# A change to a kernel

A Trainium2 kernel in raw Bass. Each change is traced through the code before it is run; then its result is given, and at the end why.

## The inputs

From the reference program:

~~~python
D_MODEL = 2048
BATCH = 1
SEQ = 512
DEPTH = 1
DEC_BATCH = 1
DEC_SEQ = 32
PAST_LEN = 256
CHUNK = 64
EPS = 1e-6
D_CONV = D_MODEL // 2
CONV_WIDTH = 31
CONV_STATE = CONV_WIDTH - 1
N_HEADS = 8
D_HEAD = 64
D_VHEAD = 2 * D_HEAD
D_ATTN = N_HEADS * D_VHEAD
ROPE_THETA = 10000.0
Q_BLOCK = 128
NEG_INF = -1e30
PEER_HEADS = 8
PEER_NKEYS = 128
PEER_EXPERTS = PEER_NKEYS * PEER_NKEYS
PEER_DKEY = 128
PEER_TOPK = 16
PEER_BLOCK = 128
OFF_GLU_A = 0
OFF_GLU_B = OFF_GLU_A + D_CONV
OFF_Q = OFF_GLU_B + D_CONV
OFF_K = OFF_Q + N_HEADS * 2 * D_HEAD
OFF_V = OFF_K + N_HEADS * 2 * D_HEAD
OFF_GATE_C = OFF_V + D_ATTN
OFF_GATE_A = OFF_GATE_C + D_MODEL
D_IN_PROJ = OFF_GATE_A + D_MODEL
kernel_name = "hybrid_conformer_diffattn_peer_stream_step"
_drawn_inputs = setup_inputs
def setup_inputs(seed: int = 0) -> dict:
    key = jax.random.key(seed)
    ks = jax.random.split(key, 32)
    nrm = jax.random.normal
    f = jnp.float32
    L = DEPTH
    return {
        'x_prompt': nrm(ks[0], (BATCH, SEQ, D_MODEL), f),
        'x_sample': nrm(ks[1], (DEC_BATCH, DEC_SEQ, D_MODEL), f),
        'cache_attn_k': nrm(ks[2], (L, DEC_BATCH, PAST_LEN, N_HEADS, 2, D_HEAD), f),
        'cache_attn_v': nrm(ks[3], (L, DEC_BATCH, PAST_LEN, N_HEADS, D_VHEAD), f),
        'state_conv': nrm(ks[4], (L, DEC_BATCH, CONV_STATE, D_CONV), f) * 0.5,
        'norm1_g': 1.0 + 0.02 * nrm(ks[5], (L, D_MODEL), f),
        'w_in': nrm(ks[6], (L, D_MODEL, D_IN_PROJ), f) * D_MODEL ** -0.5,
        'conv_dw_w': nrm(ks[7], (L, CONV_WIDTH, D_CONV), f) * CONV_WIDTH ** -0.5,
        'conv_dw_b': 0.02 * nrm(ks[8], (L, D_CONV), f),
        'conv_ln_g': 1.0 + 0.02 * nrm(ks[9], (L, D_CONV), f),
        'conv_ln_b': 0.02 * nrm(ks[10], (L, D_CONV), f),
        'w_conv_out': nrm(ks[11], (L, D_CONV, D_MODEL), f) * D_CONV ** -0.5,
        'q_norm_g': 1.0 + 0.02 * nrm(ks[12], (L, D_HEAD), f),
        'k_norm_g': 1.0 + 0.02 * nrm(ks[13], (L, D_HEAD), f),
        'lambda_q1': 0.1 * nrm(ks[14], (L, D_HEAD), f),
        'lambda_k1': 0.1 * nrm(ks[15], (L, D_HEAD), f),
        'lambda_q2': 0.1 * nrm(ks[16], (L, D_HEAD), f),
        'lambda_k2': 0.1 * nrm(ks[17], (L, D_HEAD), f),
        'subln_g': 1.0 + 0.02 * nrm(ks[18], (L, D_VHEAD), f),
        'w_attn_out': nrm(ks[19], (L, D_ATTN, D_MODEL), f) * D_ATTN ** -0.5,
        'w_out': nrm(ks[20], (L, D_MODEL, D_MODEL), f) * D_MODEL ** -0.5,
        'norm2_g': 1.0 + 0.02 * nrm(ks[21], (L, D_MODEL), f),
        'peer_wq': nrm(ks[22], (L, D_MODEL, PEER_HEADS * PEER_DKEY), f) * D_MODEL ** -0.5,
        'peer_k1': nrm(ks[23], (L, PEER_NKEYS, PEER_DKEY // 2), f) * (PEER_DKEY // 2) ** -0.5,
        'peer_k2': nrm(ks[24], (L, PEER_NKEYS, PEER_DKEY // 2), f) * (PEER_DKEY // 2) ** -0.5,
        'peer_u': nrm(ks[25], (L, PEER_EXPERTS, D_MODEL), f) * D_MODEL ** -0.5,
        'peer_v': nrm(ks[26], (L, PEER_EXPERTS, D_MODEL), f) * 0.5,
    }
def setup_inputs(seed=0):
    import zlib
    import numpy as np
    out = dict(_drawn_inputs(seed))
    spreads = {}
    factors = {'conv_ln_g': 7.93,
     'conv_ln_b': 8.538,
     'lambda_q1': 3.953,
     'subln_g': 2.691,
     'q_norm_g': 2.923,
     'k_norm_g': 2.78,
     'norm2_g': 2.754}
    for name, (base, spread) in spreads.items():
        noise = np.random.default_rng([zlib.crc32(name.encode()), seed]).standard_normal(out[name].shape)
        drawn = base * np.exp(spread * noise) if base else spread * noise
        out[name] = __import__('jax').numpy.asarray(drawn.astype(out[name].dtype))
    for name, factor in factors.items():
        out[name] = (out[name] * factor).astype(out[name].dtype)
    return out
~~~

## The kernel

This version passes the check below. Parts that the changes do not touch are left out, as marked.

~~~python
import numpy as np
import concourse.bass as bass
from concourse import mybir
from concourse.alu_op_type import AluOpType as ALU
from contextlib import ExitStack
F32 = mybir.dt.float32
F32R = mybir.dt.float32r
U32 = mybir.dt.uint32
ACT = mybir.ActivationFunctionType
AX = mybir.AxisListType
P = 128
TP, TS = 512, 32
T = TP + TS
HT = T // 2
PAST = 256
DM = 2048
NH = 8
DH = 64
KD = DM // P
KC = 8
TAPS = 31
HIST = TAPS - 1
CHUNK = 64
EPS = 1e-6
LAM0 = 0.8 - 0.6
TOPK = 16
NKEY = 128
UNITW = 2048
NZ, NA, NC_, NO, NQ, NU, NV = 72, 8, 8, 16, 8, 128, 128
U_ATT = NZ
U_OUT = NZ + NA + NC_
U_PQ = U_OUT + NO
U_PU = U_PQ + NQ
U_PV = U_PU + NU
UNITS = U_PV + NV
ZPH = 9
QT = TP // P
STEPS = QT + 1
GRP = 8
NGRP = NKEY // GRP
GB = 16
NGB = T // GB
TOPK_UNITS = 6
TT = 5
LN_PIECE = 4
C_COS, C_SIN, C_ID, C_BLK, C_PERM, C_ONES, C_NEG, C_END = np.cumsum([0, TP, TP, P, P, P, P, 64]).tolist()
L_IOTA, L_IOTA16, L_BLK16, L_END = np.cumsum([0, P, 16, P]).tolist()
# ... lines 48 to 51 left out
    def __init__(self, sem):
        self.sem, self.base, self.n, self.trip = sem, 0, 0, None
    def by(self, ins, k=1):
        self.n += k
        return ins.then_inc(self.sem, k)
    def value(self):
        return self.base + self.n
    def loop(self, i, per):
        self.outer = self.base + self.n
        self.base, self.n, self.trip = i * per + self.outer, 0, per
    def endloop(self, rounds):
        assert self.n == self.trip, (self.n, self.trip)
        self.base, self.n = self.outer + rounds * self.trip, 0
def build(nc, w_all, x_t, consts, late, params, lams, keys_t, past_k, past_v, hist,
          y_t, k_t, v_n, cst_p, cst_s):
    ctx = ExitStack()
    with ctx:
# ... lines 69 to 71 left out
            def __init__(self, at, size):
                self.at, self.end = at, at + size
            def take(self, name, shape, dt=F32):
                n = int(np.prod(shape[1:])) * 4
                assert self.at + n <= self.end, (name, self.at + n - self.end)
                t = nc.alloc_sbuf_tensor_at(name, shape, dt, offset=self.at)
                self.at += (n + 31) // 32 * 32
                return t
        BIG = 2 * KD * T * 4
        HALF = BIG // 2
        X0, Y0 = base, base + BIG
# ... lines 83 to 92 left out
        MT = misc.at
        MEND = top
# ... lines 95 to 116 left out
        rs1 = az.take("rs1", [P, T])
        xs = Area(Y0, HALF).take("xs", [P, KD, T])
        a0 = Area(Y0 + HALF, HALF)
        xsq = a0.take("xsq", [P, 2, T])
        xsum = a0.take("xsum", [P, T])
        lam_sb = a0.take("lam_sb", [P, 4, DH])
        am = Area(X0, BIG)
        c_hi = am.take("c_hi", [P, KC, T], F32R)
        c_lo = am.take("c_lo", [P, KC, T], F32R)
# ... lines 126 to 151 left out
        e_t = ag.take("e_t", [P, T])
# ... lines 153 to 156 left out
        late_sb = ag.take("late_sb", [P, L_END])
        GO = ag.at
# ... lines 159 to 169 left out
        ssub = ak.take("ssub", [P, NH * TOPK])
        isel = ak.take("isel", [P, 2, NH * TOPK])
        aw = Area(GO, Y0 + BIG - GO)
        g_st = aw.take("g_st", [P, 2, NKEY, GB])
        oh2 = aw.take("oh2", [P, 8, NKEY], F32R)
        oh1h = aw.take("oh1h", [P, 8, NKEY], F32R)
        oh1l = aw.take("oh1l", [P, 8, NKEY], F32R)
        av = Area(X0, BIG)
        wt_hi = av.take("wt_hi", [P, 2, GRP, T], F32R)
        wt_lo = av.take("wt_lo", [P, 2, GRP, T], F32R)
        avy = Area(Y0, BIG)
        acc = avy.take("acc", [P, KD, T])
        a_st = avy.take("a_st", [P, GRP, T])
        gl_st = avy.take("gl_st", [P, NGB, GRP, GB])
        pair = [ctx.enter_context(nc.psum_tensor(f"pair{i}", [P, 2, 512], F32)) for i in range(2)]
        S = ctx.enter_context(nc.psum_tensor("S", [P, 2, 512], F32))
        TO = ctx.enter_context(nc.psum_tensor("TO", [P, 2, 512], F32))
        PV = [p[:, :, 0:HT] for p in pair]
        SV, TOV = S[:, :, 0:HT], TO[:, :, 0:HT]
        def two(ap):
            return ap.rearrange("p (a b) -> p a b", a=2)
        gate_scr = nc.dram_tensor("gate_scr", (2 * KD, P, T), F32, kind="Internal").ap()
        x2_scr = nc.dram_tensor("x2_scr", (KD, P, T), F32, kind="Internal").ap()
        a_scr = nc.dram_tensor("a_scr", (NKEY, P, T), F32, kind="Internal").ap()
        g_scr = nc.dram_tensor("g_scr", (NGB, P, NKEY, GB), F32, kind="Internal").ap()
        def sem(name):
            return ctx.enter_context(nc.semaphore(name))
        w_loaded = [sem("w_loaded0"), sem("w_loaded1")]
        hi_ready, lo_ready = sem("hi_ready"), sem("lo_ready")
        unit_done = sem("unit_done")
        tile_done = sem("tile_done")
        dve_step, act_step = sem("dve_step"), sem("act_step")
        const_loaded, late_loaded = sem("const_loaded"), sem("late_loaded")
        x_loaded = [sem(f"x_loaded{i}") for i in range(4)]
        xsq_added = sem("xsq_added")
        xhi_ready, xlo_ready, lam_ready, u_zeroed = sem("xhi_ready"), sem("xlo_ready"), sem("lam_ready"), sem("u_zeroed")
        zb_full, z_taken = sem("zb_full"), sem("z_taken")
        sq_ready, stat_ready, std_ready = sem("sq_ready"), sem("stat_ready"), sem("std_ready")
# ... lines 208 to 220 left out
        x2_ready, x2_stored, h2_ready = sem("x2_ready"), [sem("x2_stored0"), sem("x2_stored1")], sem("h2_ready")
# ... lines 222 to 224 left out
        a_stored = [sem("a_stored0"), sem("a_stored1")]
        scores_ready, scores_taken, chosen, chosen_t, chosen_taken = (
            sem("scores_ready"), sem("scores_taken"), sem("chosen"), sem("chosen_t"), sem("chosen_taken"))
        gsum_ready = sem("gsum_ready")
        oh_ready, grp_done, grp_taken = sem("oh_ready"), sem("grp_done"), sem("grp_taken")
        g_stored = [sem("g_stored0"), sem("g_stored1")]
        acc_loaded, al_loaded, gl_loaded, w_prepped = sem("acc_loaded"), sem("al_loaded"), sem("gl_loaded"), sem("w_prepped")
        acc_added, y_stored = sem("acc_added"), sem("y_stored")
        block = ctx.enter_context(nc.Block())
        @block.sync
        def _(sp):
            def load_w(pairno, slot):
                sp.dma_start(raw[:, slot, :], w_all[bass.ds(pairno * 2 + slot, 1)].rearrange("a p n -> p (a n)"))\
                    .then_inc(w_loaded[slot], 16)
            for s in (av_ready, conv_done, cstate_stored, norm_done, v_stored, tr_ready, exp_done, k_stored, sc_ready,
                      o_ready, at_ready, *gate_stored, *a_stored, *g_stored, *x2_stored):
                sp.sem_inc(s, 1)
            for i in range(4):
                sp.dma_start(xs[:, 4 * i:4 * i + 4, :], x_t[:, 4 * i:4 * i + 4, :]).then_inc(x_loaded[i], 16)
                if i in (0, 1):
                    load_w(0, i)
            def z_loads(hp, last):
                for r in range(2):
                    h = hp * 2 + r
                    for i in range(ZPH):
                        n = r * ZPH + i
                        sp.wait_ge(lo_ready, hp * (2 * ZPH) + (n + 1))
                        load_w(hp * ZPH + (n // 2 + 1), n % 2)
                        if i == 1:
                            sp.wait_ge(av_ready, h * STEPS + 1)
                            sp.dma_start(pk[:, :], past_k[bass.ds(h, 1)].rearrange("a p n -> p (a n)"))\
                                .then_inc(past_loaded, 16)
                            sp.wait_ge(cstate_stored, h * 32 + 1)
                            sp.dma_start(pv[:, :, :], past_v[bass.ds(h, 1)].rearrange("a p b n -> p (a b) n"))\
                                .then_inc(past_loaded, 16)
                        if i == 2:
                            sp.wait_ge(conv_done, h + 1)
                            sp.dma_start(u[:, HIST + TP:HIST + TP + HIST],
                                         hist[bass.ds(h, 1)].rearrange("a p n -> p (a n)")).then_inc(hist_loaded, 16)
                        if i == 5:
                            sp.wait_ge(norm_done, h * 3 + 2 + 1)
                            sp.dma_start(k_t[bass.ds(h, 1)].rearrange("a p n -> p (a n)"), kn_t[:, :])\
                                .then_inc(k_stored, 16)
                            sp.wait_ge(v_ready, h + 1)
                            sp.dma_start(v_n[0:TP, bass.ds(h, 1), :].rearrange("(b p) a n -> p b (a n)", p=P), v_tok[:, :, :])\
                                .then_inc(v_stored, 16)
                            sp.dma_start(v_n[TP:T, bass.ds(h, 1), :].rearrange("p a n -> p (a n)"), v_smp[0:TS, :])\
                                .then_inc(v_stored, 16)
                        if i == 7:
                            sp.wait_ge(glu_ready, h + 1)
                            sp.dma_start(cst_p[bass.ds(h, 1)].rearrange("a p n -> p (a n)"), u[:, TP:TP + HIST])\
                                .then_inc(cstate_stored, 16)
                            o = HIST + TP + TS
                            sp.dma_start(cst_s[bass.ds(h, 1)].rearrange("a p n -> p (a n)"), u[:, o:o + HIST])\
                                .then_inc(cstate_stored, 16)
# ... lines 280 to 287 left out
            def merge_loads(v, gate0, tile0):
                for n in range(2):
                    sp.wait_ge(lo_ready, v * 2 + (n + 1 + NZ + tile0 // 2))
                    load_w(v + ((NZ + tile0 // 2) // 2 + 1), n)
                    for k in range(2):
                        ct = v * 4 + (2 * n + k)
                        sp.wait_ge(m_taken, ct + (tile0 + 1))
                        sp.dma_start(gt[:, k, :], gate_scr[bass.ds(ct + gate0, 1)].rearrange("a p n -> p (a n)"))\
                            .then_inc(gt_loaded[k], 16)
# ... lines 297 to 301 left out
            with sp.Fori(0, NO // 2) as v:
                for n in range(2):
                    sp.wait_ge(lo_ready, v * 2 + (n + 1 + U_OUT))
                    load_w(v + (U_OUT // 2 + 1), n)
                    sp.wait_ge(x2_ready, v * 2 + (n + 1))
                    sp.dma_start(xt[:, n, :], x_t[:, bass.ds(v * 2 + n, 1), :].rearrange("p a n -> p (a n)"))\
                        .then_inc(xt_loaded[n], 16)
            sp.wait_ge(unit_done, NZ + NO)
            sp.dma_start(ksb[:, :], keys_t).then_inc(late_loaded, 16)
            sp.dma_start(late_sb[:, :], late).then_inc(late_loaded, 16)
            with sp.Fori(0, (NQ + NU) // 2) as v:
                for n in range(2):
                    sp.wait_ge(lo_ready, v * 2 + (n + 1 + U_PQ))
                    load_w(v + (U_PQ // 2 + 1), n)
            for s in a_stored:
                sp.wait_ge(s, 16 * NU // 2 + 1)
            for s in g_stored:
                sp.wait_ge(s, 16 * NGB // 2 + 1)
            for s in x2_stored:
                sp.wait_ge(s, 16 * KD // 2 + 1)
            sp.wait_ge(oh_ready, NGB * 4)
            sp.wait_ge(grp_done, 2 + NGB * 4)
            def load_ag(g):
                sp.dma_start(a_st[:, :, :], a_scr[bass.ds(g * GRP, GRP)].rearrange("c p n -> p c n")).then_inc(al_loaded, 16)
                sp.dma_start(gl_st[:, :, :, :].rearrange("p b c n -> p b (c n)"),
                             g_scr[:, :, bass.ds(g * GRP, GRP), :].rearrange("b p c n -> p b (c n)"))\
                    .then_inc(gl_loaded, 16)
            load_ag(0)
            sp.dma_start(acc[:, :, :], x2_scr.rearrange("c p n -> p c n")).then_inc(acc_loaded, 16)
            sp.wait_ge(w_prepped, GRP)
            load_ag(1)
            with sp.Fori(0, NGRP - 2) as g:
                for n in range(GRP):
                    sp.wait_ge(lo_ready, g * GRP + (n + 1 + U_PV))
                    load_w(g * (GRP // 2) + (U_PV // 2 + 1 + n // 2), n % 2)
                sp.wait_ge(w_prepped, g * GRP + 2 * GRP)
                load_ag(g + 2)
            for n in range(2 * GRP - 2):
                sp.wait_ge(lo_ready, (NGRP - 2) * GRP + n + 1 + U_PV)
                load_w((NGRP - 2) * (GRP // 2) + U_PV // 2 + 1 + n // 2, n % 2)
            for d in range(KD):
# ... lines 343 to 347 left out
        def _(pool):
            pool.memset(u[:, 0:HIST], 0.0).then_inc(u_zeroed, 1)
            def lo(w, slot):
                pool.wait_ge(hi_ready, w + 1)
                pool.tensor_tensor(w_lo[:, slot, :], raw[:, slot, :], w_hi[:, slot, :].bitcast(F32), ALU.subtract)\
                    .then_inc(lo_ready, 1)
            with pool.Fori(0, U_PU // 2 + 1) as v:
                for n in range(2):
                    lo(v * 2 + n, n)
            pool.wait_ge(rs2_ready, 1)
            with pool.Fori(0, NU // 2) as v:
                for n in range(2):
                    pool.wait_ge(ab_full, v * 2 + (n + 1 + 2))
                    pool.tensor_tensor(ab[:, n, :], ab[:, n, :], rs2[:, :], ALU.mult).then_inc(ab_scaled, 1)
                    lo(v * 2 + (n + U_PU + 2), n)
            with pool.Fori(0, NV // 2 - 1) as v:
# ... lines 364 to 366 left out
        def _(act):
            own = Count(act_step)
            for dst, src in ((cst, consts), (par, params)):
                act.dma_start(dst[:, :], src).then_inc(const_loaded, 16)
            act.dma_start(lam_sb[:, :, :], lams).then_inc(const_loaded, 16)
            act.sem_inc(ab_full, 2)
            def hi(pairno, slot):
                act.wait_ge(w_loaded[slot], pairno * 16 + 16)
                act.activation(w_hi[:, slot, :], raw[:, slot, :], ACT.Copy).then_inc(hi_ready, 1)
            act.wait_ge(const_loaded, 48)
            for k in range(KD):
                act.wait_ge(x_loaded[k // 4], 16)
                if k >= 2:
                    act.wait_ge(xsq_added, k - 1)
                act.activation(xsq[:, k % 2, :], xs[:, k, :], ACT.Square)
                act.activation(h_hi[:, k, :], xs[:, k, :], ACT.Copy, scale=par[:, P_G1 + k:P_G1 + k + 1])\
                    .then_inc(xhi_ready, 1)
                if k in (4, 8):
                    hi(0, k // 4 - 1)
            act.wait_ge(stat_ready, 1)
            act.activation(rs1[:, :], SV, ACT.Sqrt, scale=1.0 / DM, bias=sm[:, S_EPS:S_EPS + 1]).then_inc(std_ready, 1)
            act.wait_ge(lam_ready, 1)
            act.activation(sm[:, S_L + 2:S_L + 4], sm[:, S_L:S_L + 2], ACT.Exp).then_inc(std_ready, 1)
            def std(inv_n):
                act.activation(rstd[:, :], SV, ACT.Sqrt, scale=inv_n, bias=sm[:, S_EPS:S_EPS + 1]).then_inc(std_ready, 1)
# ... lines 392 to 414 left out
            def values_out(h):
                act.wait_ge(vt_ready, h + 1)
                act.wait_ge(v_stored, h * 32 + 1)
                own.by(act.activation(v_tok[:, :, :].rearrange("p b n -> p (b n)"), TO[:, 0, :], ACT.Copy))
                act.activation(v_smp[0:TS, :], TO[0:TS, 1, 0:P], ACT.Copy).then_inc(v_ready, 1)
            def att_exp(g, i):
                pr = TS if i == QT else P
                keys = PAST + TS if i == QT else (i + 1) * P
                act.wait_ge(nmax_ready, g + 1)
                act.wait_ge(tr_ready, g + 1)
                for c in range(2):
                    ins = act.activation(e[0:pr, c, 0:keys], S[0:pr, c, 0:keys], ACT.Exp, scale=DH ** -0.5,
                                         bias=sm[0:pr, S_NM + c:S_NM + c + 1], accum_out=sm[0:pr, S_SUM + c:S_SUM + c + 1])
                    (own.by(ins) if c == 0 else ins.then_inc(exp_done, 1))
            def att_at(g, i):
                act.wait_ge(tr_ready, g + 1 + 1)
                act.wait_ge(av_ready, g + 1)
                if i < QT:
                    act.activation(a_t[:, 0:(i + 1) * P], TO[:, 0, 0:(i + 1) * P], ACT.Copy).then_inc(at_ready, 1)
                else:
                    own.by(act.activation(a_t[:, 0:2 * TS], TO[:, 0, 0:2 * TS], ACT.Copy))
                    act.activation(a_t[0:TS, 2 * TS:3 * TS], TO[0:TS, 0, 2 * TS:3 * TS], ACT.Copy).then_inc(at_ready, 1)
            def att_o(h, g, i):
                w = TS if i == QT else P
                act.wait_ge(av_ready, g + 1 + 1)
                if i == 0:
                    act.wait_ge(norm_done, h * 3 + 1)
                act.activation(oraw[:, i * P:i * P + w], TO[:, 1, 0:w], ACT.Copy).then_inc(o_ready, 1)
                if i == QT:
                    act.wait_ge(o_ready, g + 1 + 1)
                    act.wait_ge(norm_done, h * 3 + 2 + 1)
                    act.activation(sq[:, :], oraw[:, :], ACT.Square).then_inc(sq_ready, 1)
# ... lines 447 to 467 left out
            def merge_hi(v, n, unit0):
                act.wait_ge(tile_done, v * 4 + (2 * n + 2 + 2 * unit0))
                hi(v + ((NZ + unit0) // 2 + 1), n)
# ... lines 471 to 505 left out
            def u_slot(v, n, groups=None):
                m = v * 2 + n
                act.wait_ge(unit_done, m + (1 + NZ + NO + NQ))
                act.activation(two(ab[:, n, :]), PV[n], ACT.Copy).then_inc(ab_full, 1)
                hi(v + (U_PU // 2 + 1), n)
                if groups:
                    groups()
                act.wait_ge(ab_scaled, m + 1)
                act.wait_ge(a_stored[n], v * 16 + 1)
                act.activation(gb[:, n, :], ab[:, n, :], ACT.Gelu).then_inc(gelu_done, 1)
                act.wait_ge(gelu_done, m + 1)
                act.dma_start(a_scr[bass.ds(m, 1)].rearrange("a p n -> p (a n)"), gb[:, n, :]).then_inc(a_stored[n], 16)
            for s in range(TT):
                with act.Fori(0, TOPK_UNITS // 2) as v:
                    for n in range(2):
                        u_slot(v + s * TOPK_UNITS // 2, n)
                w = TS if s == TT - 1 else P
                act.wait_ge(chosen_t, s + 1)
                own.by(act.activation(e_t[:, s * P:s * P + w], S[:, 0, 0:w], ACT.Exp))
                own.by(act.activation(i1_t[:, s * P:s * P + w], S[:, 0, P:P + w], ACT.Copy))
                act.activation(i2_t[:, s * P:s * P + w], S[:, 0, 2 * P:2 * P + w], ACT.Copy).then_inc(chosen_taken, 1)
            banks = [S[:, 0, :], S[:, 1, :], TO[:, 0, :], TO[:, 1, :]]
            act.sem_inc(grp_taken, 4)
            v0 = TT * TOPK_UNITS // 2
            with act.Fori(0, NGB // 2) as v:
                for b in range(2):
                    for n in range(2):
                        def groups():
                            for q in range(2):
                                gg = v * 8 + (4 * b + 2 * n + q)
                                act.wait_ge(grp_done, gg + 3)
                                if n == 0 and q == 0:
                                    act.wait_ge(g_stored[b], v * 16 + 1)
                                t0 = 8 * n + 4 * q
                                act.activation(g_st[:, b, :, t0:t0 + 4].rearrange("p c t -> p t c"),
                                               banks[2 * n + q].rearrange("p (t c) -> p t c", t=4), ACT.Copy)\
                                    .then_inc(grp_taken, 1)
# ... lines 543 to 555 left out
        def _(dve):
            V = nc.vector
            own = Count(dve_step)
            def settle():
                dve.wait_ge(dve_step, own.value())
            own.by(V.memset(sm[:, :], EPS))
            own.by(V.memset(xsum[:, :], 0.0))
            dve.wait_ge(const_loaded, 48)
            for k in range(KD):
                dve.wait_ge(xhi_ready, k + 1)
                settle() if k == 0 else dve.wait_ge(xlo_ready, k)
                V.tensor_tensor(xsum[:, :], xsum[:, :], xsq[:, k % 2, :], ALU.add).then_inc(xsq_added, 1)
                V.scalar_tensor_tensor(h_lo[:, k, :], xs[:, k, :], par[:, P_G1 + k:P_G1 + k + 1],
                                       h_hi[:, k, :].bitcast(F32), ALU.mult, ALU.subtract).then_inc(xlo_ready, 1)
            own.by(V.tensor_scalar(sm[:, S_SUB:S_SUB + 1], par[:, P_SUB:P_SUB + 1], 1.0 - LAM0, None, ALU.mult))
            own.by(V.tensor_tensor(lam_sb[:, 0:2, :], lam_sb[:, 0:2, :], lam_sb[:, 2:4, :], ALU.mult))
            settle()
            V.tensor_reduce(sm[:, S_L:S_L + 2], lam_sb[:, 0:2, :], AX.X, ALU.add).then_inc(lam_ready, 1)
            dve.wait_ge(std_ready, 2)
            own.by(V.reciprocal(rs1[:, :], rs1[:, :]))
# ... lines 576 to 626 left out
            def att_max(g, i):
                pr = TS if i == QT else P
                keys = PAST + TS if i == QT else (i + 1) * P
                dve.wait_ge(sc_ready, g + 1 + 1)
                own.by(V.tensor_reduce(sm[0:pr, S_MX:S_MX + 2], S[0:pr, :, 0:keys], AX.X, ALU.max))
                settle()
                dve.wait_ge(exp_done, g + 1)
                V.tensor_scalar(sm[0:pr, S_NM:S_NM + 2], sm[0:pr, S_MX:S_MX + 2], -(DH ** -0.5), None, ALU.mult)\
                    .then_inc(nmax_ready, 1)
            def att_mix(g, i):
                pr = TS if i == QT else P
                keys = PAST + TS if i == QT else (i + 1) * P
                dve.wait_ge(exp_done, g + 1 + 1)
                own.by(V.reciprocal(sm[0:pr, S_RC:S_RC + 2], sm[0:pr, S_SUM:S_SUM + 2]))
                settle()
                own.by(V.tensor_scalar(e[0:pr, 0, 0:keys], e[0:pr, 0, 0:keys], sm[0:pr, S_RC:S_RC + 1], None, ALU.mult))
                own.by(V.tensor_tensor(sm[0:pr, S_C1:S_C1 + 1], sm[0:pr, S_RC + 1:S_RC + 2], sm[0:pr, S_NLAM:S_NLAM + 1], ALU.mult))
                settle()
                V.scalar_tensor_tensor(e[0:pr, 0, 0:keys], e[0:pr, 1, 0:keys], sm[0:pr, S_C1:S_C1 + 1],
                                       e[0:pr, 0, 0:keys], ALU.mult, ALU.add).then_inc(a_ready, 1)
            def glu(h, j):
                dve.wait_ge(z_taken, h * 7 + 3)
                dve.wait_ge(hist_loaded, h * 16 + 16)
                a, b = zb[:, 1 - j, :], zb[:, j, :]
                own.by(V.scalar_tensor_tensor(u[:, HIST:HIST + TP], b[:, 0:TP], 1.0, a[:, 0:TP], ALU.add, ALU.mult))
                V.scalar_tensor_tensor(u[:, HIST + TP + HIST:], b[:, TP:T], 1.0, a[:, TP:T], ALU.add, ALU.mult)\
                    .then_inc(glu_ready, 1)
# ... lines 654 to 717 left out
            def att_tile(v, n, k):
                ct = v * 4 + (2 * n + k)
                dve.wait_ge(tile_done, ct + 1)
                dve.wait_ge(gt_loaded[k], v * 32 + (16 * n + 16))
                V.scalar_tensor_tensor(two(m1[:, bass.ds(ct, 1), :].rearrange("p a n -> p (a n)")), two(gt[:, k, :]), 1.0,
                                       PV[k], ALU.add, ALU.mult).then_inc(m_taken, 1)
# ... lines 724 to 888 left out
            with dve.Fori(0, NGB // 2) as v:
                for gq in range(8):
                    dve.wait_ge(grp_done, v * 8 + (gq + 1))
                    for q in range(4):
# ... lines 893 to 897 left out
                        ins = V.tensor_scalar(oh1l[:, sl, :], iota, c1, e_t[:, bass.ds(t, 1)], ALU.is_equal, ALU.mult)
                    ins.then_inc(oh_ready, 1)
            def prep(par_, c):
                a = a_st[:, c, :]
                own.by(V.tensor_tensor(a.rearrange("p (b n) -> p b n", n=GB), a.rearrange("p (b n) -> p b n", n=GB),
                                       gl_st[:, :, c, :], ALU.mult))
                settle()
                own.by(V.tensor_copy(wt_hi[:, par_, c, :], a))
                settle()
                V.tensor_tensor(wt_lo[:, par_, c, :], a, wt_hi[:, par_, c, :].bitcast(F32), ALU.subtract).then_inc(w_prepped, 1)
            def add(q, d, k):
                dve.wait_ge(tile_done, q + (2 * KD + 1))
                V.tensor_tensor(two(acc[:, d, :]), PV[k], two(acc[:, d, :]), ALU.add).then_inc(acc_added, 1)
            dve.wait_ge(unit_done, NZ + NO + NQ + NU)
            dve.wait_ge(al_loaded, 16)
            dve.wait_ge(gl_loaded, 16)
            for c in range(GRP):
                prep(0, c)
            dve.wait_ge(acc_loaded, 16)
            def group(g, par_, more):
                for n in range(GRP):
                    for k in range(2):
                        q = g * KD + (2 * n + k)
                        dve.wait_ge(acc_added, q + 1)
                        add(q, 2 * n + k, k)
                    if more and 3 <= n < 7:
                        if n == 3:
                            dve.wait_ge(al_loaded, g * 16 + 32)
                            dve.wait_ge(gl_loaded, g * 16 + 32)
                        prep(1 - par_, 2 * (n - 3))
                        prep(1 - par_, 2 * (n - 3) + 1)
# ... lines 929 to 936 left out
        def _(pe):
# ... lines 938 to 955 left out
            neg = cst[0:1, C_NEG:C_NEG + CHUNK]
            def spread(out, m, src, start=True, stop=True):
                for f in range(2):
                    last = mm(out[:, f, 0:HT], m, src[:, f * HT:(f + 1) * HT], start=start, stop=stop)
                return last
            pe.sem_inc(grp_done, 2)
            pe.wait_ge(const_loaded, 48)
            pe.wait_ge(xsq_added, KD)
            spread(S, ones, xsum).then_inc(stat_ready, 1)
            pe.wait_ge(xlo_ready, KD)
            def stats(h, i):
                pe.wait_ge(sq_ready, h * 3 + (i + 1))
                pe.wait_ge(std_ready, h * 3 + (i + 2))
                if i == 2:
                    pe.wait_ge(exp_done, h * STEPS + STEPS + 1)
                spread(S, ones if i == 2 else blk, sq).then_inc(stat_ready, 1)
            def rot(h, i):
                pe.wait_ge(z_taken, h * 7 + (i + 1))
                if i == 0:
                    pe.wait_ge(o_ready, h * STEPS + 1)
                else:
                    pe.wait_ge(rot_taken, h * 2 + i)
                spread(TO, perm, xg).then_inc(rot_ready, 1)
            def values(h, j):
                pe.wait_ge(zb_full, h * ZPH + 5)
                pe.wait_ge(rot_taken, h * 2 + 2)
                for b in range(QT):
                    nc.tensor.transpose(TO[:, 0, b * P:(b + 1) * P], zb[:, j, b * P:(b + 1) * P], ident)
                nc.tensor.transpose(TO[0:TS, 1, 0:P], zb[:, j, TP:T], ident).then_inc(vt_ready, 1)
            def carry(out):
                mm(out, ident, ident[:, 0:2], start=True, stop=True)
# ... lines 987 to 1045 left out
            def order(hooks, i):
                return {4 * q + 3: hooks[(i, q)] for q in range(4) if (i, q) in hooks}
# ... lines 1048 to 1063 left out
            def merge_unit(v, n, unit0, rhs_hi, rhs_lo):
                pe.wait_ge(lo_ready, v * 2 + (n + 1 + NZ + unit0))
                for k in range(2):
                    pe.wait_ge(m_taken, v * 4 + (2 * n + k + 1 + 2 * unit0))
                    product(PV[k], n, KC * k, range(KC), rhs_hi, rhs_lo).then_inc(tile_done, 1)
# ... lines 1069 to 1089 left out
            def rms2():
                pe.wait_ge(osum_ready, 1)
                spread(S, ones, osq).then_inc(ostat_ready, 1)
# ... lines 1093 to 1102 left out
            def u_unit(v, n, hooks=None):
                pe.wait_ge(lo_ready, v * 2 + (n + 1 + U_PU))
                pe.wait_ge(ab_full, v * 2 + (n + 1))
                product(PV[n], n, 0, range(KD), h2_hi, h2_lo, hooks).then_inc(unit_done, 1)
            for tt in range(TT):
                w = TS if tt == TT - 1 else P
                if tt:
                    pe.wait_ge(chosen_taken, tt)
                for s, bank in ((0, S), (1, TO)):
                    d = slice(s * DH, (s + 1) * DH)
                    for h in range(NH):
                        last = mm(bank[0:w, h // 4, (h % 4) * P:(h % 4 + 1) * P], qp[d, h, tt * P:tt * P + w], ksb[d, :],
                                  start=True, stop=True)
                last.then_inc(scores_ready, 1)
                with pe.Fori(0, TOPK_UNITS // 2) as v:
                    for n in range(2):
                        u_unit(v + tt * TOPK_UNITS // 2, n)
                pe.wait_ge(chosen, tt + 1)
                for x, src in enumerate((ssub[:, :], isel[:, 0, :], isel[:, 1, :])):
                    last = nc.tensor.transpose(S[:, 0, x * P:x * P + w], src[0:w, :], ident[0:w, 0:w])
                last.then_inc(chosen_t, 1)
            pe.wait_ge(chosen_taken, TT)
            spread(TO, late_sb[:, L_BLK16:L_BLK16 + P], e_t).then_inc(gsum_ready, 1)
            banks = [S[:, 0, :], S[:, 1, :], TO[:, 0, :], TO[:, 1, :]]
            v0 = TT * TOPK_UNITS // 2
            with pe.Fori(0, NGB // 2) as v:
                for b in range(2):
                    for n in range(2):
                        def gates(q, b=b, n=n):
                            gq = 4 * b + 2 * n + q
                            pe.wait_ge(oh_ready, v * 8 + (gq + 1))
                            pe.wait_ge(grp_taken, v * 8 + (gq + 1))
                            bank = banks[gq % 4]
                            for t in range(4):
                                sl = 4 * (gq % 2) + t
                                mm(bank[:, t * P:(t + 1) * P], oh2[:, sl, :], oh1h[:, sl, :], start=True, stop=False)
                                last = mm(bank[:, t * P:(t + 1) * P], oh2[:, sl, :], oh1l[:, sl, :], start=False, stop=True)
                            last.then_inc(grp_done, 1)
                        u_unit(v * 2 + (v0 + b), n, {3: lambda g=gates: g(0), 11: lambda g=gates: g(1)})
            v1 = v0 + NGB
            with pe.Fori(0, NU // 2 - v1) as v:
                for n in range(2):
                    u_unit(v + v1, n)
            pe.wait_ge(ab_full, 2 + NU)
            with pe.Fori(0, NGRP // 2) as v:
                for b in range(2):
                    pe.wait_ge(w_prepped, v * (2 * GRP) + (b + 1) * GRP)
                    for n in range(GRP):
                        pe.wait_ge(lo_ready, v * (2 * GRP) + (b * GRP + n + 1 + U_PV))
                        for k in range(2):
                            pe.wait_ge(acc_added, v * (2 * KD) + (b * KD + 2 * n + k + 1))
                            last = None
                            for c in range(GRP):
                                o = (c * 2 + k) * P
                                wh, wl = w_hi[:, n % 2, o:o + P], w_lo[:, n % 2, o:o + P]
                                for y, (a, r_) in enumerate(((wh, wt_hi), (wh, wt_lo), (wl, wt_hi))):
                                    for f in range(2):
                                        last = mm(PV[k][:, f, :], a, r_[:, b, c, f * HT:(f + 1) * HT],
                                                  start=(c == 0 and y == 0), stop=(c == GRP - 1 and y == 2))
                            last.then_inc(tile_done, 1)
def _constants():
    half = DH // 2
    inv = (10000.0 ** (-np.arange(half, dtype=np.float32) / half)).astype(np.float32)
    ang = np.arange(TP, dtype=np.float32)[None, :] * np.tile(inv, P // half)[:, None]
    i = np.arange(P)
    blk = (i[:, None] // DH == i[None, :] // DH).astype(np.float32)
    perm = np.zeros((P, P), np.float32)
    for m in range(P):
        if m % DH < half:
            perm[m + half, m] = -1.0
        else:
            perm[m - half, m] = 1.0
    c = np.zeros((P, C_END), np.float32)
    c[:, C_COS:C_COS + TP] = np.cos(ang)
    c[:, C_SIN:C_SIN + TP] = np.sin(ang)
    c[:, C_ID:C_ID + P] = np.eye(P)
    c[:, C_BLK:C_BLK + P] = blk
    c[:, C_PERM:C_PERM + P] = perm
    c[:, C_ONES:C_ONES + P] = 1.0
    c[:, C_NEG:C_NEG + 64] = -1e30
    late = np.zeros((P, L_END), np.float32)
    late[:, L_IOTA:L_IOTA + P] = i[None, :]
    late[:, L_IOTA16:L_IOTA16 + 16] = np.arange(16)[None, :]
    late[:, L_BLK16:L_BLK16 + P] = i[:, None] // TOPK == i[None, :] // TOPK
    return c, late
def _tiles(w):
    k, n = w.shape
    return w.reshape(k // P, P, n // P, P).transpose(2, 1, 0, 3)
def kernel(**inputs):
# ... lines 1192 to 1211 left out
    params = np.concatenate([
# ... lines 1213 to 1215 left out
        np.tile(a["q_norm_g"][0], 2)[:, None], np.tile(a["k_norm_g"][0], 2)[:, None], a["subln_g"][0][:, None]], axis=1)
# ... lines 1217 to 1227 left out
    aps = {k: nc.dram_tensor(k, v.shape, mybir.dt.from_np(v.dtype), kind="ExternalInput").ap() for k, v in arrays.items()}
    aps |= {k: nc.dram_tensor(k, s, F32, kind="ExternalOutput").ap() for k, s in outs.items()}
# ... lines 1230 to 1234 left out
    def state(s):
        return s.reshape(NH * P, HIST).T[None, None]
# ... lines 1237 to 1239 left out
~~~

## The check

Each version is built for the chip and then run in the instruction-level simulator with its race detector on. The run must end, and the outputs must be finite and agree with the reference within bounds. A version can fail by a data race, a semaphore race, a deadlock, NaN or inf, wrong values, a read of memory that it has not written, or a refusal by the build. The simulator fills memory that was never written with NaN and refuses most reads of bytes that still belong to an earlier tile.

## Change 1, to the kernel above

~~~diff
--- before.py
+++ after.py
@@ -40,7 +40,7 @@
 NGRP = NKEY // GRP
 GB = 16
 NGB = T // GB
-TOPK_UNITS = 6
+TOPK_UNITS = 8
 TT = 5
 LN_PIECE = 4
 C_COS, C_SIN, C_ID, C_BLK, C_PERM, C_ONES, C_NEG, C_END = np.cumsum([0, TP, TP, P, P, P, P, 64]).tolist()
@@ -117,9 +117,8 @@
         rs1 = az.take("rs1", [P, T])
         xs = Area(Y0, HALF).take("xs", [P, KD, T])
         a0 = Area(Y0 + HALF, HALF)
-        xsq = a0.take("xsq", [P, 2, T])
-        xsum = a0.take("xsum", [P, T])
-        lam_sb = a0.take("lam_sb", [P, 4, DH])
+        xsq = a0.take("xsq", [P, KD, T])
+        lam_sb = Area(MT, MEND - MT).take("lam_sb", [P, 4, DH])
         am = Area(X0, BIG)
         c_hi = am.take("c_hi", [P, KC, T], F32R)
         c_lo = am.take("c_lo", [P, KC, T], F32R)
@@ -174,13 +173,12 @@
         oh2 = aw.take("oh2", [P, 8, NKEY], F32R)
         oh1h = aw.take("oh1h", [P, 8, NKEY], F32R)
         oh1l = aw.take("oh1l", [P, 8, NKEY], F32R)
-        av = Area(X0, BIG)
-        wt_hi = av.take("wt_hi", [P, 2, GRP, T], F32R)
-        wt_lo = av.take("wt_lo", [P, 2, GRP, T], F32R)
-        avy = Area(Y0, BIG)
-        acc = avy.take("acc", [P, KD, T])
+        avx, avy = Area(X0, BIG), Area(Y0, BIG)
+        acc = avx.take("acc", [P, KD, T])
         a_st = avy.take("a_st", [P, GRP, T])
         gl_st = avy.take("gl_st", [P, NGB, GRP, GB])
+        wt_hi = [a.take(f"wt_hi{i}", [P, GRP, T], F32R) for i, a in enumerate((avy, avx))]
+        wt_lo = [a.take(f"wt_lo{i}", [P, GRP, T], F32R) for i, a in enumerate((avy, avx))]
         pair = [ctx.enter_context(nc.psum_tensor(f"pair{i}", [P, 2, 512], F32)) for i in range(2)]
         S = ctx.enter_context(nc.psum_tensor("S", [P, 2, 512], F32))
         TO = ctx.enter_context(nc.psum_tensor("TO", [P, 2, 512], F32))
@@ -201,7 +199,7 @@
         dve_step, act_step = sem("dve_step"), sem("act_step")
         const_loaded, late_loaded = sem("const_loaded"), sem("late_loaded")
         x_loaded = [sem(f"x_loaded{i}") for i in range(4)]
-        xsq_added = sem("xsq_added")
+        xsq_act, xsq_pool, xsq_dve = sem("xsq_act"), sem("xsq_pool"), sem("xsq_dve")
         xhi_ready, xlo_ready, lam_ready, u_zeroed = sem("xhi_ready"), sem("xlo_ready"), sem("lam_ready"), sem("u_zeroed")
         zb_full, z_taken = sem("zb_full"), sem("z_taken")
         sq_ready, stat_ready, std_ready = sem("sq_ready"), sem("stat_ready"), sem("std_ready")
@@ -228,7 +226,8 @@
         gsum_ready = sem("gsum_ready")
         oh_ready, grp_done, grp_taken = sem("oh_ready"), sem("grp_done"), sem("grp_taken")
         g_stored = [sem("g_stored0"), sem("g_stored1")]
-        acc_loaded, al_loaded, gl_loaded, w_prepped = sem("acc_loaded"), sem("al_loaded"), sem("gl_loaded"), sem("w_prepped")
+        acc_loaded = [sem(f"acc_loaded{i}") for i in range(4)]
+        al_loaded, gl_loaded, w_prepped = sem("al_loaded"), sem("gl_loaded"), sem("w_prepped")
         acc_added, y_stored = sem("acc_added"), sem("y_stored")
         block = ctx.enter_context(nc.Block())
         @block.sync
@@ -241,8 +240,9 @@
                 sp.sem_inc(s, 1)
             for i in range(4):
                 sp.dma_start(xs[:, 4 * i:4 * i + 4, :], x_t[:, 4 * i:4 * i + 4, :]).then_inc(x_loaded[i], 16)
-                if i in (0, 1):
-                    load_w(0, i)
+                if i == 1:
+                    load_w(0, 0)
+            load_w(0, 1)
             def z_loads(hp, last):
                 for r in range(2):
                     h = hp * 2 + r
@@ -309,16 +309,17 @@
             sp.wait_ge(unit_done, NZ + NO)
             sp.dma_start(ksb[:, :], keys_t).then_inc(late_loaded, 16)
             sp.dma_start(late_sb[:, :], late).then_inc(late_loaded, 16)
-            with sp.Fori(0, (NQ + NU) // 2) as v:
-                for n in range(2):
-                    sp.wait_ge(lo_ready, v * 2 + (n + 1 + U_PQ))
-                    load_w(v + (U_PQ // 2 + 1), n)
-            for s in a_stored:
-                sp.wait_ge(s, 16 * NU // 2 + 1)
+            def pq_pu_loads(lo_, hi_):
+                with sp.Fori(lo_, hi_) as v:
+                    for n in range(2):
+                        sp.wait_ge(lo_ready, v * 2 + (n + 1 + U_PQ))
+                        load_w(v + (U_PQ // 2 + 1), n)
+            g_end = (NQ + TT * TOPK_UNITS + 2 * NGB) // 2 + 2
+            pq_pu_loads(0, g_end)
             for s in g_stored:
                 sp.wait_ge(s, 16 * NGB // 2 + 1)
-            for s in x2_stored:
-                sp.wait_ge(s, 16 * KD // 2 + 1)
+            for s in a_stored:
+                sp.wait_ge(s, 16 * GRP // 2 + 1)
             sp.wait_ge(oh_ready, NGB * 4)
             sp.wait_ge(grp_done, 2 + NGB * 4)
             def load_ag(g):
@@ -327,10 +328,27 @@
                              g_scr[:, :, bass.ds(g * GRP, GRP), :].rearrange("b p c n -> p b (c n)"))\
                     .then_inc(gl_loaded, 16)
             load_ag(0)
-            sp.dma_start(acc[:, :, :], x2_scr.rearrange("c p n -> p c n")).then_inc(acc_loaded, 16)
+            pq_pu_loads(g_end, (NQ + NU) // 2)
+            for s in x2_stored:
+                sp.wait_ge(s, 16 * KD // 2 + 1)
             sp.wait_ge(w_prepped, GRP)
+            for s in a_stored:
+                sp.wait_ge(s, 16 * GRP + 1)
             load_ag(1)
-            with sp.Fori(0, NGRP - 2) as g:
+            for n in range(GRP):
+                sp.wait_ge(lo_ready, n + 1 + U_PV)
+                load_w(U_PV // 2 + 1 + n // 2, n % 2)
+                if n == 0:
+                    sp.wait_ge(unit_done, NZ + NO + NQ + NU)
+                if n < 2:
+                    for i in (2 * n, 2 * n + 1):
+                        sp.dma_start(acc[:, 4 * i:4 * i + 4, :], x2_scr[4 * i:4 * i + 4].rearrange("c p n -> p c n"))\
+                            .then_inc(acc_loaded[i], 16)
+            for s in a_stored:
+                sp.wait_ge(s, 16 * NU // 2 + 1)
+            sp.wait_ge(w_prepped, 2 * GRP)
+            load_ag(2)
+            with sp.Fori(1, NGRP - 2) as g:
                 for n in range(GRP):
                     sp.wait_ge(lo_ready, g * GRP + (n + 1 + U_PV))
                     load_w(g * (GRP // 2) + (U_PV // 2 + 1 + n // 2), n % 2)
@@ -351,7 +369,13 @@
                 pool.wait_ge(hi_ready, w + 1)
                 pool.tensor_tensor(w_lo[:, slot, :], raw[:, slot, :], w_hi[:, slot, :].bitcast(F32), ALU.subtract)\
                     .then_inc(lo_ready, 1)
-            with pool.Fori(0, U_PU // 2 + 1) as v:
+            for k in range(1, KD, 2):
+                pool.wait_ge(x_loaded[k // 4], 16)
+                pool.tensor_tensor(xsq[:, k, :], xs[:, k, :], xs[:, k, :], ALU.mult).then_inc(xsq_pool, 1)
+                if k == KD // 2 - 1:
+                    lo(0, 0)
+            lo(1, 1)
+            with pool.Fori(1, U_PU // 2 + 1) as v:
                 for n in range(2):
                     lo(v * 2 + n, n)
             pool.wait_ge(rs2_ready, 1)
@@ -376,13 +400,13 @@
             act.wait_ge(const_loaded, 48)
             for k in range(KD):
                 act.wait_ge(x_loaded[k // 4], 16)
-                if k >= 2:
-                    act.wait_ge(xsq_added, k - 1)
-                act.activation(xsq[:, k % 2, :], xs[:, k, :], ACT.Square)
                 act.activation(h_hi[:, k, :], xs[:, k, :], ACT.Copy, scale=par[:, P_G1 + k:P_G1 + k + 1])\
                     .then_inc(xhi_ready, 1)
-                if k in (4, 8):
-                    hi(0, k // 4 - 1)
+                if k % 4 == 0:
+                    act.activation(xsq[:, k, :], xs[:, k, :], ACT.Square).then_inc(xsq_act, 1)
+                if k == KD // 2 - 1:
+                    hi(0, 0)
+            hi(0, 1)
             act.wait_ge(stat_ready, 1)
             act.activation(rs1[:, :], SV, ACT.Sqrt, scale=1.0 / DM, bias=sm[:, S_EPS:S_EPS + 1]).then_inc(std_ready, 1)
             act.wait_ge(lam_ready, 1)
@@ -516,14 +540,17 @@
                 act.wait_ge(gelu_done, m + 1)
                 act.dma_start(a_scr[bass.ds(m, 1)].rearrange("a p n -> p (a n)"), gb[:, n, :]).then_inc(a_stored[n], 16)
             for s in range(TT):
-                with act.Fori(0, TOPK_UNITS // 2) as v:
+                v_end = (s + 1) * TOPK_UNITS // 2 - 1
+                with act.Fori(0, TOPK_UNITS // 2 - 1) as v:
                     for n in range(2):
                         u_slot(v + s * TOPK_UNITS // 2, n)
+                u_slot(v_end, 0)
                 w = TS if s == TT - 1 else P
                 act.wait_ge(chosen_t, s + 1)
                 own.by(act.activation(e_t[:, s * P:s * P + w], S[:, 0, 0:w], ACT.Exp))
                 own.by(act.activation(i1_t[:, s * P:s * P + w], S[:, 0, P:P + w], ACT.Copy))
                 act.activation(i2_t[:, s * P:s * P + w], S[:, 0, 2 * P:2 * P + w], ACT.Copy).then_inc(chosen_taken, 1)
+                u_slot(v_end, 1)
             banks = [S[:, 0, :], S[:, 1, :], TO[:, 0, :], TO[:, 1, :]]
             act.sem_inc(grp_taken, 4)
             v0 = TT * TOPK_UNITS // 2
@@ -559,12 +586,13 @@
             def settle():
                 dve.wait_ge(dve_step, own.value())
             own.by(V.memset(sm[:, :], EPS))
-            own.by(V.memset(xsum[:, :], 0.0))
+            settle()
             dve.wait_ge(const_loaded, 48)
             for k in range(KD):
+                if k % 4 == 2:
+                    dve.wait_ge(x_loaded[k // 4], 16)
+                    V.tensor_tensor(xsq[:, k, :], xs[:, k, :], xs[:, k, :], ALU.mult).then_inc(xsq_dve, 1)
                 dve.wait_ge(xhi_ready, k + 1)
-                settle() if k == 0 else dve.wait_ge(xlo_ready, k)
-                V.tensor_tensor(xsum[:, :], xsum[:, :], xsq[:, k % 2, :], ALU.add).then_inc(xsq_added, 1)
                 V.scalar_tensor_tensor(h_lo[:, k, :], xs[:, k, :], par[:, P_G1 + k:P_G1 + k + 1],
                                        h_hi[:, k, :].bitcast(F32), ALU.mult, ALU.subtract).then_inc(xlo_ready, 1)
             own.by(V.tensor_scalar(sm[:, S_SUB:S_SUB + 1], par[:, P_SUB:P_SUB + 1], 1.0 - LAM0, None, ALU.mult))
@@ -902,22 +930,23 @@
                 own.by(V.tensor_tensor(a.rearrange("p (b n) -> p b n", n=GB), a.rearrange("p (b n) -> p b n", n=GB),
                                        gl_st[:, :, c, :], ALU.mult))
                 settle()
-                own.by(V.tensor_copy(wt_hi[:, par_, c, :], a))
-                settle()
-                V.tensor_tensor(wt_lo[:, par_, c, :], a, wt_hi[:, par_, c, :].bitcast(F32), ALU.subtract).then_inc(w_prepped, 1)
+                own.by(V.tensor_copy(wt_hi[par_][:, c, :], a))
+                settle()
+                V.tensor_tensor(wt_lo[par_][:, c, :], a, wt_hi[par_][:, c, :].bitcast(F32), ALU.subtract).then_inc(w_prepped, 1)
             def add(q, d, k):
                 dve.wait_ge(tile_done, q + (2 * KD + 1))
                 V.tensor_tensor(two(acc[:, d, :]), PV[k], two(acc[:, d, :]), ALU.add).then_inc(acc_added, 1)
-            dve.wait_ge(unit_done, NZ + NO + NQ + NU)
             dve.wait_ge(al_loaded, 16)
             dve.wait_ge(gl_loaded, 16)
             for c in range(GRP):
                 prep(0, c)
-            dve.wait_ge(acc_loaded, 16)
+            dve.wait_ge(unit_done, NZ + NO + NQ + NU)
             def group(g, par_, more):
                 for n in range(GRP):
                     for k in range(2):
                         q = g * KD + (2 * n + k)
+                        if par_ == 0 and k == 0 and n % 2 == 0:
+                            dve.wait_ge(acc_loaded[n // 2], 16)
                         dve.wait_ge(acc_added, q + 1)
                         add(q, 2 * n + k, k)
                     if more and 3 <= n < 7:
@@ -960,8 +989,13 @@
                 return last
             pe.sem_inc(grp_done, 2)
             pe.wait_ge(const_loaded, 48)
-            pe.wait_ge(xsq_added, KD)
-            spread(S, ones, xsum).then_inc(stat_ready, 1)
+            for k in range(KD):
+                if k % 2:
+                    pe.wait_ge(xsq_pool, k // 2 + 1)
+                else:
+                    pe.wait_ge(xsq_dve if k % 4 else xsq_act, k // 4 + 1)
+                last = spread(S, ones, xsq[:, k, :], start=(k == 0), stop=(k == KD - 1))
+            last.then_inc(stat_ready, 1)
             pe.wait_ge(xlo_ready, KD)
             def stats(h, i):
                 pe.wait_ge(sq_ready, h * 3 + (i + 1))
@@ -1114,31 +1148,36 @@
                         last = mm(bank[0:w, h // 4, (h % 4) * P:(h % 4 + 1) * P], qp[d, h, tt * P:tt * P + w], ksb[d, :],
                                   start=True, stop=True)
                 last.then_inc(scores_ready, 1)
-                with pe.Fori(0, TOPK_UNITS // 2) as v:
+                with pe.Fori(0, TOPK_UNITS // 2 - 1) as v:
                     for n in range(2):
                         u_unit(v + tt * TOPK_UNITS // 2, n)
-                pe.wait_ge(chosen, tt + 1)
-                for x, src in enumerate((ssub[:, :], isel[:, 0, :], isel[:, 1, :])):
-                    last = nc.tensor.transpose(S[:, 0, x * P:x * P + w], src[0:w, :], ident[0:w, 0:w])
-                last.then_inc(chosen_t, 1)
-            pe.wait_ge(chosen_taken, TT)
-            spread(TO, late_sb[:, L_BLK16:L_BLK16 + P], e_t).then_inc(gsum_ready, 1)
+                def choices_t():
+                    pe.wait_ge(chosen, tt + 1)
+                    for x, src in enumerate((ssub[:, :], isel[:, 0, :], isel[:, 1, :])):
+                        last = nc.tensor.transpose(S[:, 0, x * P:x * P + w], src[0:w, :], ident[0:w, 0:w])
+                    last.then_inc(chosen_t, 1)
+                def gate_sums():
+                    pe.wait_ge(chosen_taken, TT)
+                    spread(TO, late_sb[:, L_BLK16:L_BLK16 + P], e_t).then_inc(gsum_ready, 1)
+                v_end = (tt + 1) * TOPK_UNITS // 2 - 1
+                u_unit(v_end, 0)
+                u_unit(v_end, 1, {3: choices_t, 10: gate_sums} if tt == TT - 1 else {3: choices_t})
             banks = [S[:, 0, :], S[:, 1, :], TO[:, 0, :], TO[:, 1, :]]
             v0 = TT * TOPK_UNITS // 2
             with pe.Fori(0, NGB // 2) as v:
                 for b in range(2):
                     for n in range(2):
-                        def gates(q, b=b, n=n):
-                            gq = 4 * b + 2 * n + q
-                            pe.wait_ge(oh_ready, v * 8 + (gq + 1))
-                            pe.wait_ge(grp_taken, v * 8 + (gq + 1))
-                            bank = banks[gq % 4]
-                            for t in range(4):
-                                sl = 4 * (gq % 2) + t
-                                mm(bank[:, t * P:(t + 1) * P], oh2[:, sl, :], oh1h[:, sl, :], start=True, stop=False)
-                                last = mm(bank[:, t * P:(t + 1) * P], oh2[:, sl, :], oh1l[:, sl, :], start=False, stop=True)
-                            last.then_inc(grp_done, 1)
-                        u_unit(v * 2 + (v0 + b), n, {3: lambda g=gates: g(0), 11: lambda g=gates: g(1)})
+                        def gates(x, b=b, n=n):
+                            gq, t = 4 * b + 2 * n + x // 4, x % 4
+                            if t == 0:
+                                pe.wait_ge(oh_ready, v * 8 + (gq + 1))
+                                pe.wait_ge(grp_taken, v * 8 + (gq + 1))
+                            out, sl = banks[gq % 4][:, t * P:(t + 1) * P], 4 * (gq % 2) + t
+                            mm(out, oh2[:, sl, :], oh1h[:, sl, :], start=True, stop=False)
+                            last = mm(out, oh2[:, sl, :], oh1l[:, sl, :], start=False, stop=True)
+                            if t == 3:
+                                last.then_inc(grp_done, 1)
+                        u_unit(v * 2 + (v0 + b), n, {2 * x + 1: (lambda x=x, g=gates: g(x)) for x in range(8)})
             v1 = v0 + NGB
             with pe.Fori(0, NU // 2 - v1) as v:
                 for n in range(2):
@@ -1157,7 +1196,7 @@
                                 wh, wl = w_hi[:, n % 2, o:o + P], w_lo[:, n % 2, o:o + P]
                                 for y, (a, r_) in enumerate(((wh, wt_hi), (wh, wt_lo), (wl, wt_hi))):
                                     for f in range(2):
-                                        last = mm(PV[k][:, f, :], a, r_[:, b, c, f * HT:(f + 1) * HT],
+                                        last = mm(PV[k][:, f, :], a, r_[b][:, c, f * HT:(f + 1) * HT],
                                                   start=(c == 0 and y == 0), stop=(c == GRP - 1 and y == 2))
                             last.then_inc(tile_done, 1)
 def _constants():
~~~

### Trace

1. Hunks in order.
- `TOPK_UNITS` goes from 6 to 8.
- `xsq` becomes [P,16,T], `xsum` goes, `lam_sb` moves to `MT`.
- `acc` moves to X, `wt_hi/wt_lo` become two tiles each, one in Y and one in X.
- `xsq_added` becomes three semaphores, `acc_loaded` becomes four.
- SP: the first weight loads move, PQ/PU loads are split at `g_end`, `load_ag(0)` and `load_ag(1)` come earlier, and `acc` loads in four parts.
- Pool squares odd k. ACT squares k%4==0, with `hi(0,0)` and `hi(0,1)` moved.
- ACT splits the last pair of each top-k round.
- DVE squares k%4==2, uses the split weight tiles, and waits `unit_done` later.
- PE sums 16 squares in PSUM, runs transposes and gate sums as hooks, and spreads the gates over eight hooks.

2. Space, in bytes per partition. T=544, so a row is 2176; BIG=2*16*2176=69632 and HALF=34816. `xsq` is 16*2176=34816, exactly HALF. Y holds `a_st` 8*2176=17408, `gl_st` 34*8*16*4=17408, `wt_hi0` 17408 and `wt_lo0` 17408, which is 69632 exactly. X holds `acc` 34816 plus 2*17408, also 69632. All are multiples of 32, so each `take` assert holds with no slack.

3. Do the square counts match? ACT makes k=0,4,8,12 and PE waits `k // 4 + 1` = 1,2,3,4. Pool makes 1,3,...,15 and PE waits `k // 2 + 1` = 1..8. DVE makes 2,6,10,14 and PE waits 1..4. Every k has one writer and every `xs` read follows its `x_loaded`. Pool touches only SBUF, as the Trainium skill's PSUM page demands. Each half of S accumulates in its own bank with start only at k=0, so no second start clears the sum. The counts match.

4. Which waits left with `xsum`? The memset of `sm` is settled before any `xsq_dve` increment. PE needs `xsq_dve`, then raises `stat_ready`, then ACT reads `S_EPS`. That chain still covers the bias. PE then waits `xlo_ready` 16, each after `xhi_ready`, so h_hi and h_lo are complete and all `xs` readers are finished.

5. Can startup lock? Pool does k=1,3,5,7 then `lo(0,0)`, needing `hi_ready` 1. ACT gives it after k=7, needing x parts 0 and 1 and `w_loaded[0]`, neither of which waits on Pool. `lo(1,1)` needs `hi(0,1)`, after ACT's loop. The Pool loop resumes at v=1 with unit 2, whose load waits on `lo_ready` 1. No cycle.

6. `lam_sb` now takes 1024 bytes at `MT`. Who else writes there early? Its DMA is issued at once, and DVE reads it up to `lam_ready`. Pool's `memset(u[:, 0:HIST])`, ACT's write of `rs1` and SP's early `pk` load are not ordered behind that read by printed lines. The addresses of `u`, `pk` and the base of `az` are in left-out lines. ACT writes after `act.wait_ge(lam_ready, 1)` are safe. No printed overlap exists, so this stays an open exposure, not a finding.

7. Top-k rounds, tt=0: units 0..5 run in the loop, then 6, then 7 with hook 3. The hook waits `chosen` 1 and transposes to S bank 0, while unit 7 accumulates in pair1. Does ACT block unit 7? Unit 7 needs `ab_full` 8, given by the initial 2 plus units 0..5, and `lo_ready` 120, from Pool's work with m=5. ACT takes unit 6, then waits `chosen_t` 1, raised inside unit 7, and only then takes unit 7. No cycle. Round 4: hook 10 waits `chosen_taken` 5, which ACT raises before `u_slot(v_end, 1)`, so it too resolves. `tt` and `w` are read while their own iteration is traced.

8. Gates: x=0..3 give gq even with t=0..3, and x=4..7 give gq odd. Hook keys are 1,3,...,15, within 16 chunks; `order` already forms key 15. Each x issues its start and its accumulating matmul together, so the next column's start clears bits of a finished sum only. Waits at t=0 and `grp_done` at t=3 keep one count per group. The first S gate follows `chosen_taken` 5 through `gate_sums`. Where hooks fire within `product` is left out.

9. Unit totals: 5*8=40, plus 68 gate units =108, leaving 20. v0=20 and v1=54, and 64-54=10 loop trips. `g_end`=(8+40+68)/2+2=60. The last first-part trip, v=59, n=1, waits `lo_ready` 118+2+104=224 and loads unit 225. The lo of unit 223 belongs to m=109, past the last gate unit 107. SP's following waits, `g_stored` 273, `oh_ready` 136 and `grp_done` 138, therefore need no later weight load. Trips 60..67 then load units 226..241. No deadlock.

10. Is `a_stored` 65 exact with later DMAs on that semaphore? `u_slot` waits `v * 16 + 1` before the next gelu, and its store comes later still. The fifth store per slot is issued only past 65, so the warning about DMAs sharing a semaphore does not bite. 65 covers a units 0..7, 129 covers 0..15, and 1025 covers all before `load_ag(2)`.

11. Is Y free at `load_ag(0)`? `g_st` is drained by `g_stored`, the one-hots by `grp_done`, and `e_t/i1_t/i2_t` use ends with `oh_ready` and the gate sums. DVE's `wt_hi[0]` follows `al_loaded`, so it inherits these waits. `rs2` is still read by Pool for units after 107, and `ab`, `gb` by ACT; their placement is left out. Nothing printed puts them in Y.

12. Is X free for `acc`? SP waits `unit_done` 72+16+8+128=224 before the four loads, after PE's last h2 read. DVE waits the same before group 0, which is the first to write `wt_hi[1]`. Loads i=0,1 follow `lo_ready` 241 and i=2,3 follow 242, both units Pool finishes with m=126,127. DVE waits `acc_loaded[0]` before d=0..3 and `acc_loaded[3]` at n=6 before d=12..15. All parts are covered and no load waits on an add.

13. Later groups: `load_ag(1)` follows `w_prepped` 8, `load_ag(2)` follows 16, and the loop g=1..13 loads 3..15. Prep of group 2 into tile 0 runs in group 1 after its `tile_done` counts, when PE has finished group 0. A middle trip, g=7, waits `w_prepped` 72 and loads 9. The PE index `r_[b][:, c, ...]` fits the new lists.

14. Weighing: counts, space and order close wherever printed. The riskiest printed access is `acc` over h2, closed by SP's `unit_done` wait. What remains is a possible race on `lam_sb` at `MT`, or on `rs2`, that unseen placement alone would decide. The forecast is a pass.

Verdict before the run: it passes the check (chance of passing: 77 in 100).

### Result

The version passed the check.

## Why change 1 passed

A near version failed with a data race:

~~~text
RaceCondition: Single-core race (core 0)
WRITE(small_54) without proper synchronization with prior op WRITE(small_54) which is DVE instruction #1, but this WRITE is only synchronized with DVE instructions through #0.
Prior Instruction I-2406 : DVE Memset out=[dt.float32@small_54_set:[[18, 128], [1, 18]]] mode=Const constant=897988541  update:S[dve_step]++1
[cut]
~~~

From that version to this one:

~~~diff
--- before.py
+++ after.py
@@ -587,4 +587,5 @@
                 dve.wait_ge(dve_step, own.value())
             own.by(V.memset(sm[:, :], EPS))
+            settle()
             dve.wait_ge(const_loaded, 48)
             for k in range(KD):
~~~

The easiest place to break is the start of the DVE stream. `V.memset(sm[:, :], EPS)` writes all of `sm`. The next printed DVE write into it is `V.tensor_scalar(sm[:, S_SUB:S_SUB + 1], ...)`, with no wait of its own on `dve_step`. The old kernel covered both with `settle() if k == 0`, a line this change removes along with `xsum`. The new `settle()` right after the memset waits for `dve_step` 1.

The near version lacks just that line. Its message names the prior write: a DVE Memset, instruction #1, 18 elements wide, constant 897988541, which is the bit pattern of 1e-6, so it is `EPS` into `sm`. The later write was "only synchronized with DVE instructions through #0". That write is likely the `S_SUB` one, since the message does not name it. The waits on `x_loaded`, `const_loaded` and `xhi_ready` come from DMAs and ACT, and prove nothing about the memset.

`xsq_dve` also implies a finished memset, which ACT's `bias=sm[:, S_EPS:S_EPS + 1]` relies on through PE and `stat_ready`.

The rule comes from the message. The Trainium skill's VectorE page agrees only for a read after a write. Harm from this write pair on a chip is not run.

The trace in hindsight. Step 4 decided it, but partly: it saw that `sm` is "settled before any `xsq_dve` increment" and closed ACT's bias read. It did not name the later DVE write to `S_SUB`, the likely pair in the near version's message. Recounted and right: 69632 bytes in X and in Y, `g_end` 60, `lo_ready` 224 at trip 59, the 65, 129 and 1025 waits, and `unit_done` 224. Steps 6, 8 and 11 rested on left-out placement or on `product`. The pass settles for the checker that neither `lam_sb` at `MT` nor `rs2` raced; it shows nothing for the chip.

To carry over. When a change removes a buffer or loop step that carried a wait, list every later write and read of the other data that wait also covered, same-engine writes included, and find the line that now orders each.
